# A change to a kernel

A Trainium2 kernel in raw Bass. Each change is traced through the code before it is run; then its result is given, and at the end why.

## The inputs

From the reference program:

~~~python
D_MODEL = 1024
BATCH = 1
SEQ = 256
DEPTH = 1
CONV_DIM = 512
CONV_WIDTH = 31
GLA_HEADS = 4
GLA_DK = 128
GLA_DV = 256
GLA_LOWRANK = 16
GLA_TAU = 16.0
GLA_CHUNK = 64
QK_DIM = GLA_HEADS * GLA_DK
V_DIM = GLA_HEADS * GLA_DV
N_BRANCH = 2
N_GROUPS = 4
EXPERTS_PER_GROUP = 8
N_EXPERTS = N_GROUPS * EXPERTS_PER_GROUP
TOP_K = 2
D_EXPERT = 512
EPS = 1e-6
N_MOD = 6
IN_SIZES = (2 * CONV_DIM, QK_DIM, QK_DIM, V_DIM, V_DIM, GLA_LOWRANK, N_BRANCH * D_MODEL)
IN_DIM = 2 * CONV_DIM + 2 * QK_DIM + 2 * V_DIM + GLA_LOWRANK + N_BRANCH * D_MODEL
DEPTH_2 = 2
D_MIX = D_MODEL
HEAD_DIM = 64
RWKV_WIDTH = D_MIX // 2
RWKV_HEADS = RWKV_WIDTH // HEAD_DIM
MOBA_WIDTH = D_MIX - RWKV_WIDTH
MOBA_HEADS = MOBA_WIDTH // HEAD_DIM
DECAY_LORA = 64
ICLR_LORA = 64
GATE_LORA = 128
RWKV_PROJ = 3 * RWKV_WIDTH + DECAY_LORA + ICLR_LORA + GATE_LORA
MOBA_PROJ = 3 * MOBA_WIDTH
D_PROJ = RWKV_PROJ + MOBA_PROJ
LNX_EPS = 64e-5
MOBA_BLOCK = 256
MOBA_TOPK = 3
MOBA_Q_CHUNK = 16
MEM_LEN = 256
def setup_inputs(seed=0):
    out = dict(first_inputs(seed))
    for name, value in second_inputs(seed + 1).items():
        if name != "x":
            out[name + "_2"] = value
    return out
def setup_inputs(seed=0):
    import zlib
    import numpy as np
    out = dict(_drawn_inputs(seed))
    spreads = {}
    factors = {'g_norm1': 3.083,
     'b_dw': 6.805,
     'g_conv_ln': 5.958,
     'b_conv_ln': 8.0,
     'b_conv_pw': 8.0,
     'b_a2': 8.0,
     'g_gla_norm': 5.902,
     'b_router_g': 8.0,
     'b_router_e': 8.0,
     'final_norm_g_2': 2.861,
     'ffn1_norm_g_2': 4.603,
     'mix_norm_g_2': 3.033,
     'rwkv_a0_2': 3.18,
     'rwkv_k_k_2': 4.798,
     'rwkv_k_a_2': 3.936,
     'rwkv_ln_g_2': 5.639,
     'rwkv_ln_b_2': 6.058,
     'xattn_norm_g_2': 8.0,
     'mem_norm_g_2': 8.0,
     'ffn2_norm_g_2': 5.871}
    for name, (base, spread) in spreads.items():
        noise = np.random.default_rng([zlib.crc32(name.encode()), seed]).standard_normal(out[name].shape)
        drawn = base * np.exp(spread * noise) if base else spread * noise
        out[name] = jnp.asarray(drawn.astype(out[name].dtype))
    for name, factor in factors.items():
        out[name] = (out[name] * factor).astype(out[name].dtype)
    return out
~~~

## The kernel

This version passes the check below. Parts that the changes do not touch are left out, as marked.

~~~python
import concourse.bass as bass
from concourse import mybir
import itertools
from contextlib import ExitStack
import numpy as np
F32 = mybir.dt.float32
ALU = mybir.AluOpType
ACT = mybir.ActivationFunctionType
AX = mybir.AxisListType
P = 128
SEQ = 256
D = 1024
KD = D // P
# ... lines 14 to 19 left out
GH, GDK, GDV, LOWRANK, TAU = 4, 128, 256, 16, 16.0
NG, EPG, NE, DE = 4, 8, 32, 512
DEPTH_2 = 2
W = 512
HD = 64
NH = 8
RB = 32
XH, XHD = 4, 256
# ... lines 28 to 31 left out
EYE = 0
ONES = 1
LEV = 2
UPPER = 9
UPPER_EQ = 10
# ... lines 37 to 41 left out
C_LEV = 1
# ... lines 43 to 70 left out
NDIST = 3 * P
# ... lines 72 to 111 left out
def build(nc, a, out):
    ctx = ExitStack()
    with ctx:
# ... lines 115 to 118 left out
        bank = [ctx.enter_context(nc.psum_tensor(f"bank{n}", [P, 512], F32)) for n in range(8)]
        x = sb("x", [NT, D])
        xT = sb("xT", [KD, SEQ])
        xs = sb("xs", [NT, D])
        ring = sb("ring", [SLOTS, SLOT])
        K = sb("K", [NCONST, P])
# ... lines 125 to 129 left out
        eye = K[:, EYE, :]
# ... lines 131 to 152 left out
        def flat(t):
            return t.rearrange("p a b -> p (a b)")
# ... lines 155 to 242 left out
        def gained_by_act(act, e, gain):
            for k in (0, 1, 4, 5):
                act.wait_ge(tr_full, 4 * e + (k // 2 + 1))
                nc.scalar.activation(xT[:, k, :], tr_bank(k), ACT.Copy, scale=gain[:, k:k + 1]).then_inc(xT_act, 1)
            act.wait_ge(x_ready, e - 1)
            row_sums()
        def gained_by_dve(dve, e, gain):
            for k in (2, 3, 6, 7):
                dve.wait_ge(tr_full, 4 * e + (k // 2 + 1))
                nc.vector.tensor_scalar(xT[:, k, :], tr_bank(k), gain[:, k:k + 1], None, ALU.mult).then_inc(xT_dve, 1)
# ... lines 253 to 270 left out
        AT = sb("AT", [3, GH * P], mix)
# ... lines 272 to 421 left out
        qm = sb("qm", [4, SEQ], moba)
        km = sb("km", [4, SEQ], moba)
        vm = sb("vm", [NT, W], moba)
        sm = sb("sm", [2, 384], moba)
        pmT = sb("pmT", [2, 384], moba)
# ... lines 427 to 433 left out
        mats = ExitStack()
# ... lines 435 to 442 left out
        X = pT[:, 8:12, :].rearrange("p (c a) t -> p c (a t)", c=2)
# ... lines 444 to 463 left out
        bias_dram = nc.dram_tensor("bias_by_distance", (NH, P, NDIST), F32)
# ... lines 465 to 486 left out
        at_s = sem("at_s")
        mb_sb = sem("mb_sb")
        at_max = sem("at_max")
        at_e = sem("at_e")
        at_p = sem("at_p")
        at_t = sem("at_t")
        at_tc = sem("at_tc")
        at_o = sem("at_o")
# ... lines 495 to 545 left out
        def sync1(sp):
# ... lines 547 to 553 left out
            def read(key):
# ... lines 555 to 559 left out
                elif kind == "in":
                    sp.wait_ge(proj_full, {4: 13, 5: 15}.get(n, 2 * n + 2 if n < 4 else G_R + 2 * (n - 6) + 2))
# ... lines 562 to 579 left out
            def expert_piece(e2, p):
                m, half, e = p // 4, (p // 2) % 2, p % 2
                if m < 2:
                    src = a[("w1", "w3")[m]][0, e2 + e].rearrange("(p k) n -> p k n", p=P)
                    sp.dma_start(up_rows(p), src[:, 4 * half:4 * half + 4, :]).then_inc(moe_full[p // 2], 16)
                else:
                    src = a["w2"][0, e2 + e].rearrange("(p k) n -> p k n", p=P)
                    sp.dma_start(down_rows(p), src[:, 2 * half:2 * half + 2, :]).then_inc(moe_full[p // 2], 16)
# ... lines 588 to 651 left out
        def tensor1(pe):
# ... lines 653 to 669 left out
            def ada_mm(i):
                pe.wait_ge(ada_acc, i - 3)
                pe.wait_ge(ada_taken, i - 3)
                if 6 <= i < 10:
                    hs = slice((i % 2) * 64, (i % 2) * 64 + 64)
# ... lines 675 to 752 left out
            for g in range(G_N):
                project(g)
                for kind, n in after[g]:
# ... lines 756 to 759 left out
                    else:
# ... lines 761 to 764 left out
                        for k in range(4):
                            src = cz[:, k, :] if n == 0 else zpad[:, k, 0:SEQ]
# ... lines 767 to 783 left out
            for g in range(4):
                t, hp = g // 2, g % 2
                for c in range(2):
# ... lines 787 to 789 left out
                    hs = slice(h * P, (h + 1) * P)
# ... lines 791 to 840 left out
        def scalar1(act):
# ... lines 842 to 846 left out
            for i in range(4):
# ... lines 848 to 850 left out
                nc.scalar.activation(acc[:, i % 2, :], bank[6 + i % 2][:, :], ACT.Copy).then_inc(ada_copied, 1)
# ... lines 852 to 864 left out
            nc.scalar.activation(a1T[0:LOWRANK, :], b[0:LOWRANK, 0:SEQ], ACT.Copy).then_inc(proj_act, 1)
# ... lines 866 to 879 left out
            for g in range(G_V, G_N):
                b = full(g)
                if g < G_R:
                    half = (g - G_V) // 2
                    nc.scalar.activation(v[:, (g - G_V) % 2, half * 512:(half + 1) * 512], b[:, :],
                                         ACT.Copy).then_inc(proj_act, 1)
                else:
                    m = 2 * (g - G_R)
                    dst, kind = (srT[:, m:m + 2, :], ACT.Silu) if g < G_GATES else (
                        sgT[:, m - 2 * KD // 2:m + 2 - 2 * KD // 2, :], ACT.Sigmoid)
                    nc.scalar.activation(flat(dst), b[:, :], kind).then_inc(proj_act, 1)
# ... lines 891 to 919 left out
            for t, done in enumerate((xs_act, xs_dve)):
                nc.scalar.activation(mem[:, t, :], mem[:, t, :], ACT.Copy, scale=rstd[:, t:t + 1]).then_inc(done, 1)
            act.wait_ge(bd_psum, 1)
            nc.scalar.activation(bydist[0:NH, 0:SEQ], bank[4][0:NH, 0:SEQ], ACT.Copy).then_inc(bd_ready, 1)
# ... lines 924 to 940 left out
        def vector1(dve):
# ... lines 942 to 957 left out
            def ada_take(i):
# ... lines 959 to 962 left out
                elif 6 <= i < 10:
                    hs = slice((i % 2) * 64, (i % 2) * 64 + 64)
                    nc.vector.tensor_copy(mcol[hs, (i - 2) // 2, :], bank[5][hs, 0:KD]).then_inc(ada_taken, 1)
# ... lines 966 to 989 left out
            def convolve(n):
                for tap in itertools.islice(taps, n):
                    for k in range(4):
                        src = zpad[:, k, tap:tap + SEQ]
# ... lines 994 to 1082 left out
            def accumulate(l):
# ... lines 1084 to 1090 left out
                for ch in range(2):
                    ps = bank[6 + ch][:, :].rearrange("p (h t) -> p h t", h=GH)
                    dst = AT[:, ch, :].rearrange("p (h t) -> p h t", h=GH)
# ... lines 1094 to 1117 left out
            def merge(g, bias):
# ... lines 1119 to 1127 left out
                else:
# ... lines 1129 to 1131 left out
                    dst = flat(sgT[:, m:m + 2, :])
                    nc.vector.tensor_tensor(dst, dst, t, ALU.add).then_inc(merged, 1)
# ... lines 1134 to 1165 left out
        def tensor_moe(pe):
            w = slot_w(wait_piece(pe, J1["kv", 0]), KD, 512)
            pe.wait_ge(xT_act, 2)
            def values(t, ks):
                for k in ks:
                    last = nc.tensor.matmul(bank[4 + 2 * t][:, :], gm_first[k][:, t * P:(t + 1) * P], w[:, k, :],
                                            start=(k == 0), stop=(k == KD - 1))
                if ks[-1] == KD - 1:
                    last.then_inc(kv_psum, 1)
# ... lines 1175 to 1316 left out
        def scalar_moe(act):
            def take_values(t):
                act.wait_ge(kv_psum, t + 1)
                nc.scalar.activation(v_out[:, t, 0:512], bank[4 + 2 * t][:, :], ACT.Copy).then_inc(kv_act, 1)
# ... lines 1321 to 1345 left out
        def scalar_gathered(act):
# ... lines 1347 to 1353 left out
            nc.scalar.activation(ye[:, 0, :], y[:, 0, 0:512], ACT.Copy).then_inc(ye_act, 1)
            nc.scalar.activation(whotT[:, 1, :], y[:, 0, 0:NT * P], ACT.Copy).then_inc(whotT_ready, 1)
            gathered(0)
            with act.Fori(0, PAIRS // 2) as i:
                for q in range(2):
# ... lines 1359 to 1363 left out
                    nc.scalar.activation(hTg[:, :], bank[2][:, :], ACT.Copy).then_inc(hT_ready, 1)
                    act.wait_ge(whotT_psum, n + 1)
                    nc.scalar.activation(whotT[:, q, :], bank[3][:, 0:NT * P], ACT.Copy).then_inc(whotT_ready, 1)
                    act.wait_ge(hid_down, n * 2 + 2)
                    nc.scalar.activation(ye[:, 0, :], bank[0][:, :], ACT.Copy).then_inc(ye_act, 1)
# ... lines 1369 to 1587 left out
        N_AT = NH + XH
# ... lines 1589 to 1642 left out
        def sync2(sp):
            def load(s, src, k, n):
                sp.dma_start(slot_w(s, k, n), src).then_inc(w_full[s], 16)
            def ffn(l, n):
# ... lines 1647 to 1649 left out
                for q in range(FB + N_DOWN):
# ... lines 1651 to 1656 left out
                    if q < FB:
                        dst = slot_w(s, KD, 512)
                        sp.dma_start(dst[:, :, 0:256], up[:, :, q * 256:(q + 1) * 256]).then_inc(w_full[s], 16)
# ... lines 1660 to 1713 left out
        def pool2(pool):
            norm_rstd(pool, N_FINAL)
            pool.wait_ge(x_ready, 3)
            src = bass.AP(bias_dram, P - 1, [[NDIST - 1, P], [P * NDIST, NH], [1, SEQ]])
            pool.dma_start(biasT[:, :, :], src).then_inc(bias_loaded, 16)
# ... lines 1719 to 1755 left out
        def tensor2(pe):
            def ffn(l, n):
# ... lines 1758 to 1769 left out
                def turned(g):
                    pe.wait_ge(hid_h, per_piece(f, 1, g, 1))
                    if g:
                        pe.wait_ge(ffn_copied, copied(f, "h", g - 1))
                    for c in range(2):
                        for t in range(NT):
                            last = nc.tensor.transpose(bank[3][:, c * SEQ + t * P:c * SEQ + (t + 1) * P],
                                                       hh[:, t, c * P:(c + 1) * P], eye)
                    last.then_inc(ffn_prod, 1)
                def up(g):
# ... lines 1780 to 1794 left out
                    product("P1", lambda k: xT[:, k, first], lambda k: w[:, k, gate]).then_inc(ffn_prod, 1)
                    pe.wait_ge(hid_g, sums(f, "up_weights", g))
                    product("P2", lambda k: xT[:, 4 + k, first], lambda k: w[:, 4 + k, gate]).then_inc(ffn_prod, 1)
# ... lines 1798 to 1802 left out
                    product("P4", lambda k: xT[:, 4 + k, second], T(4)).then_inc(hid_up, 1)
# ... lines 1804 to 1847 left out
            def project(l, m):
# ... lines 1849 to 1853 left out
                if m < 11:
                    s = wait_piece2(pe, J_MIX + m // 2, l)
                    w = slot_w(s, KD, 512)
                    for c in range(2):
                        col = (m % 2) * 256 + c * P
                        for k in range(KD):
                            if (m, c) == (0, 0):
                                chunk_ready(pe, l, 1, k)
                            last = nc.tensor.matmul(b[:, c * SEQ:(c + 1) * SEQ], w[:, k, col:col + P], xT[:, k, :],
                                                    start=(k == 0), stop=(k == KD - 1))
                else:
                    t = m - 11
                    for part in range(2):
                        s = wait_piece2(pe, J_MIX + 5 + part, l)
                        w = slot_w(s, KD, 512)[:, :, 256:512] if part == 0 else slot_w(s, KD, 256)
                        for k in range(KD):
                            last = nc.tensor.matmul(b[:, part * 256:(part + 1) * 256], xT[:, k, t * P:(t + 1) * P],
# ... lines 1871 to 1880 left out
            def rwkv_operands(l):
                pe.wait_ge(lo_ready, l * 2 + 2)
                pe.wait_ge(proj_dve, l * MP_DVE + (len(BY_DVE) + MP_DVE))
                for g in range(6):
# ... lines 1885 to 1887 left out
                    for c in range(2):
                        m = 2 * pair + c
                        o = bank[g][:, c * SEQ:(c + 1) * SEQ]
                        ms_ = slice(m * P, (m + 1) * P)
                        if kind == 0:
                            last = nc.tensor.matmul(o, lora[0:64, ms_], pT[0:64, 12, :], start=True, stop=True)
                        elif kind == 1:
# ... lines 1895 to 1899 left out
                for t in range(NT):
                    for m in range(4):
                        last = nc.tensor.transpose(bank[6 + t][:, m * P:(m + 1) * P],
                                                   pT[:, 8 + m, t * P:(t + 1) * P], eye)
                    last.then_inc(lora_psum, 1)
            def cross_kv(l, g, ks=range(KD)):
                if ks[0] == 0:
                    if g < 2:
                        pe.wait_ge(lora_act, l * N_LORA + (g + 1))
                    else:
                        pe.wait_ge(kv_act, kv_done(l, g - 4 if l == 0 and g >= 6 else g - 2))
                s = wait_piece2(pe, J_KV + g // 2, l)
                w = slot_w(s, KD, 512)
                if g >= 4:
                    t = g % 2
                    for k in ks:
                        last = nc.tensor.matmul(bank[g % 2][:, :], gm[:, k, t * P:(t + 1) * P], w[:, k, :],
                                                start=(k == 0), stop=(k == KD - 1))
                else:
                    for c in range(2):
                        m = 2 * (g % 2) + c
                        for k in range(KD):
                            last = nc.tensor.matmul(bank[g % 2][:, c * SEQ:(c + 1) * SEQ], w[:, k, m * P:(m + 1) * P],
                                                    gm[:, k, :], start=(k == 0), stop=(k == KD - 1))
                if ks[-1] == KD - 1:
                    last.then_inc(kv_psum, 1)
# ... lines 1926 to 1930 left out
            def mats(l, idx, es=(0, 1)):
                c0, c1 = slice(0, P), slice(P, SEQ)
                def f(name, m, c, rows_):
                    if name == "R2":
                        return R2[rows_, m, :]
                    if name == "KK2":
                        return KK2[rows_, m, :]
                    t = {"B": aT, "KK": kk}.get(name)
                    if t is not None:
                        return t[rows_, m, c]
                    return pT[rows_, m + (4 if name == "K" else 0), c]
                if idx == 2:
                    pe.wait_ge(bonus_ready, l + 1)
                elif idx in MAT_AFTER:
                    by, done = MAT_AFTER[idx]
                    if by == "act":
                        pe.wait_ge(mat_act, l * N_MACT + done)
                    else:
                        pe.wait_ge(mat_dve, l * N_MDVE + done)
                lhs, lc_, rhs, rc_ = MATS[idx]
                if idx in (1, 3):
                    pe.wait_ge(mat_dve, l * N_MDVE + (idx + 3 + es[0]))
                    for e in es:
                        rows_ = slice(e * HD, (e + 1) * HD)
                        for m in range(4):
                            last = nc.tensor.matmul(mat_bank(idx, e)[:, m * P:(m + 1) * P],
                                                    f(lhs, m, (c0, c1)[lc_], rows_), f(rhs, m, (c0, c1)[rc_], rows_),
                                                    start=True, stop=True)
                        last.then_inc(mat_full, 1)
                    return
                for m in range(4):
                    for e in range(2):
                        rows_ = slice(e * HD, (e + 1) * HD)
                        last = nc.tensor.matmul(mat_bank(idx, e)[:, m * P:(m + 1) * P],
                                                f(lhs, m, (c0, c1)[lc_], rows_), f(rhs, m, (c0, c1)[rc_], rows_),
                                                start=True, stop=True)
# ... lines 1967 to 1999 stand in the diff
                pe.wait_ge(fac_ready, l + 1)
# ... lines 2001 to 2026 stand in the diff
                mats(l, 7)
                pe.wait_ge(mb_oc, (l + 1) * 2)
                pe.wait_ge(kv_act, (l + 1) * 8)
                def hcols(h):
                    return slice(h * HD, (h + 1) * HD)
                def blockwise(b, lhs, rhs, ch):
                    for h in range(NH):
                        for r in (low, high):
                            last = nc.tensor.matmul(b[r, hcols(h)], lhs[r, ch, hcols(h)], rhs[r, ch, hcols(h)],
                                                    start=True, stop=True)
                    return last
                for n in range(1, 6):
                    q = l * N_INV + 2 * (n - 1)
                    for ch in range(2):
# ... lines 2041 to 2044 left out
                        blockwise(bank[2 * ch], Lt, X, ch).then_inc(inv_p, 1)
                    for idx in ((10,), (11,), (12,), (4, 8), (5, 9))[n - 1]:
                        mats(l, idx)
# ... lines 2048 to 2053 left out
                vs = [slice((2 * (h % 4) + h // 4) * HD, (2 * (h % 4) + h // 4 + 1) * HD) for h in range(NH)]
                first, cross_, second = slice(0, P), slice(P, 2 * P), slice(2 * P, 3 * P)
                for ch in range(2):
                    pe.wait_ge(inv_xs, l * N_INV + 8 + ch + 1)
                    for h in range(NH):
                        last = nc.tensor.matmul(bank[2 * ch][low, hcols(h)], Loff[high, ch, hcols(h)],
                                                X[high, ch, hcols(h)], start=True, stop=True)
                    last.then_inc(u_psum, 1)
                mats(l, 13)
# ... lines 2063 to 2067 left out
                for ch in range(2):
                    pe.wait_ge(u_taken, l * N_U + ch + 1)
                    pe.wait_ge(inv_ys, l * N_INV + 8 + ch + 1)
                    for h in range(NH):
                        last = nc.tensor.matmul(bank[2 * ch + 1][low, hcols(h)], Y[low, ch, hcols(h)],
                                                Loff[low, ch, hcols(h)], start=True, stop=True)
# ... lines 2074 to 2080 left out
                def solve(ch, b):
                    for h in range(NH):
                        nc.tensor.matmul(b[low, hcols(h)], XA[:, ch, hcols(h)], RH[:, ch, hcols(h)],
                                         start=True, stop=True)
                        last = nc.tensor.matmul(b[high, hcols(h)], X[:, ch, hcols(h)], RH[:, ch, hcols(h)],
                                                start=True, stop=True)
                    last.then_inc(u_psum, 1)
                def outputs(ms_, kind):
                    for m in ms_:
                        for ch in range(2):
                            for e in range(2):
                                h = 4 * e + m
                                o = bank[m // 2][(low, high)[e], (m % 2) * SEQ:(m % 2 + 1) * SEQ]
# ... lines 2094 to 2122 left out
            def mixer_out(l, half, ks):
                s = wait_piece2(pe, J_MIXOUT + half, l)
                w = slot_w(s, KD, 512)
                for t in range(NT):
                    for k in ks:
                        last = nc.tensor.matmul(bank[4 + 2 * half + t][:, :], xT[:, k, t * P:(t + 1) * P],
                                                w[:, k, :], start=(k == 4), stop=(k == 3))
                    if ks[-1] == 3:
# ... lines 2131 to 2145 left out
            def cross_attention(l):
# ... lines 2147 to 2158 left out
                def scores(h):
                    if h == 0:
                        pe.wait_ge(kv_loaded, (l + 1) * 32)
                    pe.wait_ge(xq_act, l * 4 + (h + 1))
                    if h >= 2:
                        pe.wait_ge(at_e, l * N_AT + (NH + h - 1))
                    for t in range(NT):
                        for c in range(2):
                            last = nc.tensor.matmul(bank[4 + h % 2][:, t * SEQ:(t + 1) * SEQ],
                                                    qx[:, 2 * h + c, t * P:(t + 1) * P], kx[:, 2 * h + c, :],
                                                    start=(c == 0), stop=(c == 1))
                    last.then_inc(at_s, 1)
                def turned(h):
                    pe.wait_ge(at_p, l * N_AT + (NH + h + 1))
                    if h >= 2:
                        pe.wait_ge(at_tc, l * N_AT + (NH + h - 1))
                    for t in range(NT):
                        for m in range(2):
                            last = nc.tensor.transpose(bank[6 + h % 2][:, m * SEQ + t * P:m * SEQ + (t + 1) * P],
                                                       sx[:, h % 2, t * SEQ + m * P:t * SEQ + (m + 1) * P], eye)
                    last.then_inc(at_t, 1)
                def values(h):
                    pe.wait_ge(at_tc, l * N_AT + (NH + h + 1))
                    for c in range(2):
                        for m in range(2):
                            last = nc.tensor.matmul(bank[h][:, c * SEQ:(c + 1) * SEQ],
                                                    vx[:, m, h * XHD + c * P:h * XHD + (c + 1) * P],
                                                    pxT[:, h % 2, m * SEQ:(m + 1) * SEQ],
                                                    start=(m == 0), stop=(m == 1))
                    last.then_inc(at_o, 1)
# ... lines 2189 to 2241 left out
        def scalar2(act, st):
            def ffn(l, n):
# ... lines 2244 to 2249 left out
                def copy(dst, src):
                    nc.scalar.activation(dst, src, ACT.Copy).then_inc(ffn_copied, 1)
                def silu(t, src):
                    nc.scalar.activation(fs[:, t, :], src, ACT.Silu, scale=rstd[:, t:t + 1]).then_inc(hid_silu, 1)
                def turned(g):
                    act.wait_ge(ffn_prod, prod(f, "turned", g))
                    copy(fh[:, g, :], bank[3][:, :])
# ... lines 2257 to 2263 left out
                for g in range(1, FB):
# ... lines 2265 to 2268 left out
                    turned(g - 1)
# ... lines 2270 to 2274 left out
                turned(FB - 1)
                for n_, name in enumerate(("P1", "P5")):
                    act.wait_ge(ffn_prod, prod(f, name))
                    copy(flat(part[:, 2 * n_:2 * n_ + 2, :]), bank[BANK_OF[name]][:, :])
            def take_spread(l, where):
                act.wait_ge(r_psum, l + 1)
                nc.scalar.activation(R[:, :], where[:, 0:SEQ], ACT.Copy).then_inc(r_ready, 1)
            def mixer(l):
# ... lines 2283 to 2285 left out
                for k in range(4):
                    st(nc.scalar.activation(kk[:, k, :], pT[:, 4 + k, :], ACT.Copy,
# ... lines 2288 to 2293 left out
                for m in range(11, 13):
                    act.wait_ge(proj_full, l * MP + (G_N + m + 1))
                    nc.scalar.activation(vm[:, m - 11, :], bank[m % 8][:, :], ACT.Copy,
# ... lines 2297 to 2307 left out
                for g in range(6):
# ... lines 2309 to 2316 left out
                    else:
                        last = nc.scalar.activation(flat(gT[:, 2 * pair:2 * pair + 2, :]), bank[g][:, :], ACT.Copy)
                    last.then_inc(lora_act, 1)
                for t in range(NT):
                    act.wait_ge(lora_psum, l * N_LORA + (t + 7))
                    nc.scalar.activation(vt[:, t, :], bank[6 + t][:, :], ACT.Copy).then_inc(lora_act, 1)
# ... lines 2323 to 2328 left out
                def expo(h):
                    act.wait_ge(at_max, l * N_AT + (h + 1))
                    o = 4 * (h % 2)
                    nc.scalar.activation(sm[:, h % 2, 0:P], sm[:, h % 2, 0:P], ACT.Exp,
                                         bias=small[:, 8 + o:9 + o], accum_out=small[:, 16 + o:17 + o])
                    nc.scalar.activation(sm[:, h % 2, P:384], sm[:, h % 2, P:384], ACT.Exp,
                                         bias=small[:, 9 + o:10 + o],
                                         accum_out=small[:, 17 + o:18 + o]).then_inc(at_e, 1)
                def take_kv(g):
                    act.wait_ge(kv_psum, kv_done(l, g))
                    dst = flat(k_out[:, 2 * g:2 * g + 2, :]) if g < 4 else v_out[:, g % 2, (g // 2 - 2) * 512:
                                                                                 (g // 2 - 1) * 512]
                    nc.scalar.activation(dst, bank[g % 2][:, :], ACT.Copy).then_inc(kv_act, 1)
                for g in range(3):
# ... lines 2343 to 2361 stand in the diff
                        act.wait_ge(k_stored, (l + 1) * 16)
                        act.wait_ge(v_stored, (l + 2) * 16)
                    for e in range(2):
                        act.wait_ge(mat_full, mat_done(l, idx, e))
                        dst = four(Noff, e) if idx == 4 else four((Luk, Mrb, Mrk)[idx - 5], e)[:, :, P:2 * P]
                        nc.scalar.activation(dst, heads4(mat_bank(idx, e)[:, :]), ACT.Copy).then_inc(mat_act, 1)
                def take_u(nth, dst, src, scale=1.0):
                    act.wait_ge(u_psum, l * N_U + nth)
                    nc.scalar.activation(dst, src, ACT.Copy, scale=scale).then_inc(u_taken, 1)
                low = slice(0, HD)
                for ch in range(2):
                    act.wait_ge(inv_xs, l * N_INV + 8 + ch + 1)
                    nc.scalar.activation(XA[low, ch, :], X[low, ch, :], ACT.Copy)
                    take_u(ch + 1, Loff[low, ch, :], bank[2 * ch][low, :], -1.0)
                take_u(3, RH[:, 0, :], bank[4][:, :], -1.0)
                for ch in range(2):
                    take_u(ch + 4, X[low, ch, :], bank[2 * ch + 1][low, :])
# ... lines 2379 to 2381 left out
                for n in range(2):
                    act.wait_ge(yy_psum, l * 2 + n + 1)
                    nc.scalar.activation(flat(xT[:, 2 * n:2 * n + 2, :]), bank[n][:, :], ACT.Copy).then_inc(yy_taken, 1)
                for n in range(2):
                    act.wait_ge(gn_xc, l * 2 + (n + 1))
                    nc.scalar.activation(xs[:, 0, n * 512:(n + 1) * 512], flat(xT[:, 2 * n:2 * n + 2, :]),
                                         ACT.Square).then_inc(gn_sq, 1)
                for n in range(2):
                    act.wait_ge(heads_psum, l * N_HEADS + (n + 7))
                    st(nc.scalar.activation(xs[:, 1, n * 512:(n + 1) * 512], bank[2 + n][:, :], ACT.Ln,
                                            scale=1.0 / HD, bias=lnx_eps[:, 0:1]))
# ... lines 2393 to 2396 left out
                for k in range(4):
                    act.wait_ge(gn_norm, l * 2 + (k // 2 + 1))
                    last = nc.scalar.activation(xT[:, k, :], xT[:, k, :], ACT.Identity,
# ... lines 2400 to 2403 left out
            def cross(l):
                gained_by_act(act, l * 4 + 6, column(lc, C2, "xattn_g"))
                for g in range(4):
                    act.wait_ge(xq_psum, l * 4 + (g + 1))
                    nc.scalar.activation(flat(qx[:, 2 * g:2 * g + 2, :]), bank[g][:, :], ACT.Copy,
                                         scale=XHD ** -0.5).then_inc(xq_act, 1)
                act.wait_ge(rstd_ready, l * 4 + 7)
                def expo(h):
                    act.wait_ge(at_max, l * N_AT + (NH + h + 1))
                    if h >= 2:
                        act.wait_ge(at_t, l * N_AT + (NH + h - 1))
                    for t in range(NT):
                        ts = slice(t * SEQ, (t + 1) * SEQ)
                        o = 4 * (h % 2) + t
                        last = nc.scalar.activation(sx[:, h % 2, ts], bank[4 + h % 2][:, ts], ACT.Exp,
                                                    bias=xsm[:, o:o + 1], scale=rstd[:, t:t + 1],
                                                    accum_out=xsm[:, o + 2:o + 3])
                    last.then_inc(at_e, 1)
                def out(h):
                    act.wait_ge(at_o, l * N_AT + (NH + h + 1))
                    nc.scalar.activation(flat(xT[:, 2 * h:2 * h + 2, :]), bank[h][:, :], ACT.Copy).then_inc(xa_oc, 1)
                expo(0)
                for h in range(XH):
                    if h + 1 < XH:
                        expo(h + 1)
                    if h == 2:
                        out(1)
                    act.wait_ge(at_t, l * N_AT + (NH + h + 1))
                    if h >= 2:
                        act.wait_ge(at_o, l * N_AT + (NH + h - 1))
                    nc.scalar.activation(pxT[:, h % 2, :], bank[6 + h % 2][:, :], ACT.Copy).then_inc(at_tc, 1)
                    if h == 1:
                        out(0)
                    elif h == 2:
                        act.wait_ge(out_psum, xo_done(l, "P1"))
                        nc.scalar.activation(flat(part[:, 0:2, :]), bank[XO_BANK["P1"]][:, :], ACT.Copy).then_inc(xa_oc, 1)
# ... lines 2440 to 2448 left out
        def vector2(dve, st):
            def ffn(l, n):
# ... lines 2451 to 2457 left out
                x11, x12, x21, x22 = (xT[:, 4 * b:4 * b + 4, t * P:(t + 1) * P] for t in range(NT) for b in range(2))
# ... lines 2459 to 2596 left out
            def mixer(l):
# ... lines 2598 to 2622 left out
                for m in range(7, 11):
                    t, n = (qm, m - 7) if m < 9 else (km, m - 9)
                    take(m, t[:, 2 * n:2 * n + 2, :], HD ** -0.5 if m < 9 else None)
# ... lines 2626 to 2630 left out
                for m in range(4):
                    for ch in range(2):
                        cs = slice(ch * P, (ch + 1) * P)
# ... lines 2634 to 2674 left out
                def logits(h):
                    dve.wait_ge(at_s, l * N_AT + (h + 1))
                    b = bank[4 + h % 2]
                    o = 8 + 4 * (h % 2)
                    st(nc.vector.tensor_tensor(sm[:, h % 2, 0:P], b[:, 0:P], biasT[:, h, P:SEQ], ALU.add))
                    nc.vector.tensor_tensor(sm[:, h % 2, P:384], b[:, P:384], biasT[:, h, :],
                                            ALU.add).then_inc(mb_sb, 1)
                    dve.wait_ge(mb_sb, l * NH + (h + 1))
                    nc.vector.tensor_reduce(small[:, o:o + 1], sm[:, h % 2, 0:P], AX.X, ALU.max, negate=True)
                    nc.vector.tensor_reduce(small[:, o + 1:o + 2], sm[:, h % 2, P:384], AX.X, ALU.max,
                                            negate=True).then_inc(at_max, 1)
                def probs(h):
                    dve.wait_ge(at_e, l * N_AT + (h + 1))
                    o = 16 + 4 * (h % 2)
                    st(nc.vector.reciprocal(small[:, o + 2:o + 4], small[:, o:o + 2]))
                    st.sync()
                    st(nc.vector.tensor_scalar(sm[:, h % 2, 0:P], sm[:, h % 2, 0:P], small[:, o + 2:o + 3], None,
                                               ALU.mult))
                    nc.vector.tensor_scalar(sm[:, h % 2, P:384], sm[:, h % 2, P:384], small[:, o + 3:o + 4], None,
                                            ALU.mult).then_inc(at_p, 1)
                def blk(n):
                    return blocks[:, n, :].unsqueeze(1).to_broadcast([P, NH, HD])
                def eight(t, ch):
                    return t[:, ch, :].rearrange("p (h t) -> p h t", t=HD)
                def diagonal(idx, e, dst, mask):
                    ch = idx // 2
                    src = heads4(mat_bank(idx, e)[:, :])
                    d = eight(dst, ch)
                    dve.wait_ge(mat_full, mat_done(l, idx, e))
                    for r, c in ((slice(0, HD), slice(0, HD)), (slice(HD, P), slice(HD, P))):
                        last = nc.vector.tensor_tensor(d[r, 4 * e:4 * e + 4, :], src[r, :, c],
                                                       blocks[r, mask, :].unsqueeze(1).to_broadcast([HD, 4, HD]),
                                                       ALU.mult)
                    if mask == C_LOWER:
                        r = slice(HD, P)
                        last = nc.vector.tensor_copy(eight(Loff, ch)[r, 4 * e:4 * e + 4, :], src[r, :, 0:HD])
                    last.then_inc(mat_dve, 1)
                def masked(idx):
                    dst, at, mask = {8: (Luk, 0, UPPER), 9: (Luk, 2, UPPER), 10: (Mrb, 0, UPPER_EQ),
# ... lines 2714 to 2717 left out
                    for e in range(2):
                        dve.wait_ge(mat_full, mat_done(l, idx, e))
                        nc.vector.tensor_tensor(four(dst, e)[:, :, at * P:(at + 1) * P],
                                                heads4(mat_bank(idx, e)[:, :]),
                                                K[:, mask, :].unsqueeze(1).to_broadcast([P, 4, P]),
                                                ALU.mult).then_inc(mat_dve, 1)
                def inverse_start(ch):
                    dve.wait_ge(mat_dve, l * N_MDVE + 2 * ch + 6)
                    st(nc.vector.tensor_tensor(eight(Y, ch), eight(Lt, ch), blk(C_LEVT), ALU.mult))
                    st(nc.vector.tensor_tensor(eight(X, ch), blk(C_EYE), eight(X, ch), ALU.subtract))
                    st.sync()
                    nc.vector.tensor_tensor(eight(Y, ch), blk(C_EYE), eight(Y, ch), ALU.subtract).then_inc(inv_init, 1)
# ... lines 2730 to 2742 stand in the diff
                                                           flat(pT[:, 8 + 2 * n:10 + 2 * n, :]), ALU.mult)
                        last.then_inc(bonus_ready, 1)
                        dve.wait_ge(fac_ready, l + 1)
                        dve.wait_ge(bonus_ready, l + 1)
# ... lines 2747 to 2757 stand in the diff
                        dve.wait_ge(inv_p, q + ch + 1)
                        nc.vector.tensor_tensor(eight(Pm, ch),
                                                bank[2 * ch][:, :].rearrange("p (h t) -> p h t", t=HD),
                                                blk(C_LEV + n), ALU.mult).then_inc(inv_pm, 1)
                    masked((10, 11, 12, 8, 9)[n - 1])
                    if n == 5:
                        nc.vector.memset(XA[HD:P, :, :], 0.0)
                    if n == 1:
                        dve.wait_ge(inv_init, l * 2 + 2)
                    else:
                        dve.wait_ge(inv_xs, q)
                        dve.wait_ge(inv_ys, q)
                    for ch in range(2):
                        dve.wait_ge(inv_x, q + ch + 1)
                        nc.vector.tensor_tensor(X[:, ch, :], X[:, ch, :], bank[2 * ch][:, :],
# ... lines 2773 to 2777 left out
                for n in range(2):
                    dve.wait_ge(heads_psum, l * N_HEADS + (n + 5))
                    t = flat(xT[:, 2 * n:2 * n + 2, :])
                    nc.vector.scalar_tensor_tensor(out=t, in0=bank[n][:, :], scalar=-1.0 / HD, in1=t,
                                                   op0=ALU.mult, op1=ALU.add).then_inc(gn_xc, 1)
                for n in range(2):
                    dve.wait_ge(gn_rs, l * 2 + (n + 1))
                    t = flat(xT[:, 2 * n:2 * n + 2, :])
                    nc.vector.tensor_tensor(t, t, xs[:, 1, n * 512:(n + 1) * 512], ALU.mult).then_inc(gn_norm, 1)
                for n in range(2):
                    dve.wait_ge(gn_aff, l * 2 + (n + 1))
                    t = xT[:, 2 * n:2 * n + 2, :]
# ... lines 2790 to 2793 left out
            def cross(l):
# ... lines 2795 to 2807 left out
                def maxima(h):
                    dve.wait_ge(at_s, l * N_AT + (NH + h + 1))
                    o = 4 * (h % 2)
                    st(nc.vector.tensor_reduce(xsm[:, o:o + 2],
                                               bank[4 + h % 2][:, :].rearrange("p (t m) -> p t m", t=NT),
                                               AX.X, ALU.max, negate=True))
# ... lines 2814 to 2816 left out
                def probs(h):
                    dve.wait_ge(at_e, l * N_AT + (NH + h + 1))
                    o = 4 * (h % 2)
                    st(nc.vector.reciprocal(xsm[:, 8 + o:10 + o], xsm[:, o + 2:o + 4]))
                    st.sync()
                    for t in range(NT):
                        s_ = sx[:, h % 2, t * SEQ:(t + 1) * SEQ]
                        last = nc.vector.tensor_scalar(s_, s_, xsm[:, 8 + o + t:9 + o + t], None, ALU.mult)
                    last.then_inc(at_p, 1)
                maxima(0)
                for h in range(XH):
                    if h + 1 < XH:
                        maxima(h + 1)
                    probs(h)
                x11, x12, x21, x22 = (xT[:, 4 * b:4 * b + 4, t * P:(t + 1) * P] for t in range(NT) for b in range(2))
# ... lines 2832 to 2836 left out
                def add(dst, a_, b_):
                    return nc.vector.tensor_tensor(dst, a_, b_, ALU.add)
                def to_x(t, half, src):
                    xs_ = x[:, t, half * 512:(half + 1) * 512]
                    return add(xs_, xs_, src)
# ... lines 2842 to 2961 left out
~~~

## The check

Each version is built for the chip and then run in the instruction-level simulator with its race detector on. The run must end, and the outputs must be finite and agree with the reference within bounds. A version can fail by a data race, a semaphore race, a deadlock, NaN or inf, wrong values, a read of memory that it has not written, or a refusal by the build. The simulator fills memory that was never written with NaN and refuses most reads of bytes that still belong to an earlier tile.

## Change 1, to the kernel above

~~~diff
--- before.py
+++ after.py
@@ -1967,33 +1967,39 @@
                         if m == 3:
                             last.then_inc(mat_full, 1)
             def moba_attention(l):
-                def scores(h):
-                    r = slice((h % 2) * 64, (h % 2) * 64 + 64)
-                    if h >= 2:
-                        pe.wait_ge(mb_sb, l * NH + (h - 1))
-                    b = bank[4 + h % 2]
-                    nc.tensor.matmul(b[:, 0:P], qm[r, h // 2, 0:P], km[r, h // 2, 0:P], start=True, stop=True)
-                    nc.tensor.matmul(b[:, P:384], qm[r, h // 2, P:SEQ], km[r, h // 2, :],
-                                     start=True, stop=True).then_inc(at_s, 1)
-                def turned(h):
-                    pe.wait_ge(at_p, l * N_AT + (h + 1))
-                    if h >= 2:
-                        pe.wait_ge(at_tc, l * N_AT + (h - 1))
-                    b = bank[6 + h % 2]
-                    for c, (dst, src) in enumerate(((0, 0), (P, P), (2 * P, 2 * P))):
-                        last = nc.tensor.transpose(b[:, dst:dst + P], sm[:, h % 2, src:src + P], eye)
-                    last.then_inc(at_t, 1)
-                def values(h):
-                    pe.wait_ge(at_tc, l * N_AT + (h + 1))
-                    r = slice((h % 2) * 64, (h % 2) * 64 + 64)
-                    o = bank[2 + h // 4][r, ((h // 2) % 2) * SEQ:((h // 2) % 2 + 1) * SEQ]
-                    hs = slice(h * 64, (h + 1) * 64)
-                    nc.tensor.matmul(o, vm[:, 0, hs], pmT[:, h % 2, 0:SEQ], start=True, stop=False)
-                    nc.tensor.matmul(o[:, P:SEQ], vm[:, 1, hs], pmT[:, h % 2, SEQ:384],
-                                     start=False, stop=True).then_inc(at_o, 1)
+                def half(h):
+                    return slice((h % 2) * HD, (h % 2) * HD + HD)
+                def scores(p):
+                    if p:
+                        pe.wait_ge(mb_sb, l * NH + 2 * p)
+                    heads = (2 * p, 2 * p + 1)
+                    for h in heads:
+                        nc.tensor.matmul(bank[4 + h % 2][:, 0:P], qm[half(h), p, 0:P], km[half(h), p, 0:P],
+                                         start=True, stop=True)
+                    for h in heads:
+                        nc.tensor.matmul(bank[4 + h % 2][:, P:384], qm[half(h), p, P:SEQ], km[half(h), p, :],
+                                         start=True, stop=True).then_inc(at_s, 1)
+                def turned(p):
+                    pe.wait_ge(at_p, l * N_AT + (2 * p + 2))
+                    if p:
+                        pe.wait_ge(at_tc, l * N_AT + 2 * p)
+                    for h in (2 * p, 2 * p + 1):
+                        for c in range(3):
+                            last = nc.tensor.transpose(bank[6 + h % 2][:, c * P:(c + 1) * P],
+                                                       sm[:, h % 2, c * P:(c + 1) * P], eye)
+                        last.then_inc(at_t, 1)
+                def values(p):
+                    pe.wait_ge(at_tc, l * N_AT + (2 * p + 2))
+                    heads = (2 * p, 2 * p + 1)
+                    o = bank[2 + p // 2][:, (p % 2) * SEQ:(p % 2 + 1) * SEQ]
+                    for h in heads:
+                        nc.tensor.matmul(o[half(h), :], vm[:, 0, h * HD:(h + 1) * HD], pmT[:, h % 2, 0:SEQ],
+                                         start=True, stop=False)
+                    for h in heads:
+                        nc.tensor.matmul(o[half(h), P:SEQ], vm[:, 1, h * HD:(h + 1) * HD], pmT[:, h % 2, SEQ:384],
+                                         start=False, stop=True).then_inc(at_o, 1)
                 pe.wait_ge(lora_act, (l + 1) * N_LORA)
                 scores(0)
-                scores(1)
                 cross_kv(l, 1)
                 bonus(l)
                 cross_kv(l, 2)
@@ -2001,26 +2007,27 @@
                 mats(l, 0)
                 mats(l, 2)
                 cross_kv(l, 3)
-                low, high = range(0, 4), range(4, KD)
+                quarters = [range(n, n + 2) for n in range(0, KD, 2)]
                 if l == 0:
-                    fill = {0: [(6, low)], 1: [(6, range(4, 6))], 2: [(6, range(6, KD))], 3: [(7, range(0, 2))],
-                            4: [(7, range(2, 4))], 5: [(7, range(4, 6))], 6: [(7, range(6, KD))]}
+                    fill = [((6 + p // 2, quarters[2 * (p % 2)]), (6 + p // 2, quarters[2 * (p % 2) + 1]))
+                            for p in range(NH // 2)]
                 else:
-                    fill = {0: [(4, low), (4, high)], 1: [(5, low)], 2: [(5, high)], 3: [(6, low)], 4: [(6, high)],
-                            5: [(7, low)], 6: [(7, high)]}
-                for h in range(NH):
-                    if h == 0:
+                    fill = [((4 + p, range(0, 4)), (4 + p, range(4, KD))) for p in range(NH // 2)]
+                for p in range(NH // 2):
+                    if p == 0:
                         pe.wait_ge(mat_dve, l * N_MDVE + 4)
-                    turned(h)
-                    if h + 2 < NH:
-                        scores(h + 2)
-                    if h == 4:
+                    turned(p)
+                    if p < NH // 2 - 1:
+                        scores(p + 1)
+                    if 0 < p < 3:
+                        mats(l, 2 * p - 1, (1,))
+                    cross_kv(l, *fill[p][0])
+                    if p == 2:
                         pe.wait_ge(mat_dve, l * N_MDVE + 8)
-                    values(h)
-                    for g, ks in fill.get(h, ()):
-                        cross_kv(l, g, ks)
-                    if h < 4:
-                        mats(l, 1 + 2 * (h // 2), (h % 2,))
+                    values(p)
+                    cross_kv(l, *fill[p][1])
+                    if p < 2:
+                        mats(l, 2 * p + 1, (0,))
             def rwkv_heads(l):
                 low, high = slice(0, HD), slice(HD, P)
                 mats(l, 6)
@@ -2343,19 +2350,24 @@
                     take_kv(g)
                 expo(0)
                 take_kv(3)
-                for h in range(NH):
-                    if h + 1 < NH:
-                        expo(h + 1)
-                    act.wait_ge(at_t, l * N_AT + (h + 1))
-                    if h >= 2:
-                        act.wait_ge(at_o, l * N_AT + (h - 1))
-                    nc.scalar.activation(pmT[:, h % 2, :], bank[6 + h % 2][:, 0:384], ACT.Copy).then_inc(at_tc, 1)
-                    if h % 2 and (l or h > 3):
-                        take_kv(4 + h // 2)
-                    if h % 4 == 3:
-                        act.wait_ge(at_o, l * N_AT + (h + 1))
-                        m = 4 + 2 * (h // 4)
-                        nc.scalar.activation(flat(xT[:, m:m + 2, :]), bank[2 + h // 4][:, :],
+                expo(1)
+                for p in range(NH // 2):
+                    for h in (2 * p, 2 * p + 1):
+                        act.wait_ge(at_t, l * N_AT + (h + 1))
+                        if p:
+                            act.wait_ge(at_o, l * N_AT + (h - 1))
+                        nc.scalar.activation(pmT[:, h % 2, :], bank[6 + h % 2][:, 0:384], ACT.Copy).then_inc(at_tc, 1)
+                    if p < NH // 2 - 1:
+                        expo(2 * p + 2)
+                        expo(2 * p + 3)
+                    if l:
+                        take_kv(4 + p)
+                    elif p % 2:
+                        take_kv(6 + p // 2)
+                    if p % 2:
+                        act.wait_ge(at_o, l * N_AT + (2 * p + 2))
+                        m = 4 + 2 * (p // 2)
+                        nc.scalar.activation(flat(xT[:, m:m + 2, :]), bank[2 + p // 2][:, :],
                                              ACT.Copy).then_inc(mb_oc, 1)
                 for idx in (6, 7, 4, 5):
                     if idx == 4:
@@ -2730,13 +2742,11 @@
                 dve.wait_ge(bias_loaded, 16)
                 dve.wait_ge(mem_loaded, 64)
                 logits(0)
-                for h in range(NH):
-                    if h + 1 < NH:
-                        if h >= 1:
-                            dve.wait_ge(at_t, l * N_AT + h)
-                        logits(h + 1)
-                    probs(h)
-                    if h == 0:
+                logits(1)
+                for p in range(NH // 2):
+                    probs(2 * p)
+                    probs(2 * p + 1)
+                    if p == 0:
                         for n in range(2):
                             dve.wait_ge(heads_psum, l * N_HEADS + (n + 3))
                             last = nc.vector.tensor_tensor(flat(bon[:, 2 * n:2 * n + 2, :]), bank[6 + n][:, :],
@@ -2747,11 +2757,15 @@
                         for ch in range(2):
                             for e in range(2):
                                 diagonal(2 * ch, e, Lt, C_LOWER)
-                    elif h <= 4:
-                        ch, e = (h - 1) // 2, (h - 1) % 2
-                        diagonal(2 * ch + 1, e, X, C_LEV)
-                        if e == 1:
-                            inverse_start(ch)
+                    if p < NH // 2 - 1:
+                        dve.wait_ge(at_t, l * N_AT + (2 * p + 2))
+                        logits(2 * p + 2)
+                        logits(2 * p + 3)
+                    if 0 < p < 3:
+                        diagonal(2 * p - 1, 1, X, C_LEV)
+                        inverse_start(p - 1)
+                    if p < 2:
+                        diagonal(2 * p + 1, 0, X, C_LEV)
                 for n in range(1, 6):
                     q = l * N_INV + 2 * (n - 1)
                     for ch in range(2):
~~~

### Trace

1. The hunks, in the diff's order.
 - PE `moba_attention`: heads go in pairs `p`. `scores(p)` writes banks 4 and 5, `turned(p)` banks 6 and 7, `values(p)` bank 2 or 3. Semaphores: `mb_sb`, `at_s`, `at_p`, `at_tc`, `at_t`, `at_o`. The second `scores` call goes.
 - PE fill loop: 4 trips. `cross_kv` pieces (banks 0 and 1) come before and after `values`; `mats` 1 and 3 move; `mat_dve` waits are at `p == 0` and `p == 2`.
 - ACT loop: `expo(1)` comes after `take_kv(3)`. Each trip makes two `pmT` copies, then, where the trip has them, two `expo`, `take_kv` and the `xT` copy from bank 2 or 3, in that order.
 - DVE start: `logits(1)` comes early; `probs(2p)` and `probs(2p+1)` precede the `p == 0` block that raises `bonus_ready`.
 - DVE tail: `at_t` wait, two `logits`, and `diagonal`/`inverse_start` reordered.

2. PE scores. Does pairing break a PSUM rule? For p=0 the issues are bank 4 cols 0:128, bank 5 cols 0:128, bank 4 cols 128:384, bank 5 cols 128:384. Even heads read rows 0:64 and odd heads rows 64:128, so the two row tiles write different banks. The Trainium skill's PSUM page warns against different row tiles in one bank, and that does not occur. Each matmul is its own start/stop group, so a cleared bit costs nothing. For p=1 the wait is `mb_sb` ≥ l*NH+2, the count after `logits(0)` and `logits(1)`, which read both banks; `h % 2` picks the bank in reader and writer alike.

3. PE values. Two groups are now open in one bank: even start, odd start, even add, odd add. Does the odd start clear the even bits? `o[half(h), :]` puts even heads on partitions 0:64 (quadrants 0 and 1) and odd heads on 64:128 (quadrants 2 and 3). The PSUM page says groups in different quadrants of one bank are independent on trn2, so the even bits survive. For p=1, columns 256:512 of bank 2 are written after p=0's groups have ended. No fault.

4. Fill coverage at l=0. p=0 gives (6, 0..1), (6, 2..3); p=1 gives (6, 4..5), (6, 6..7); p=2 and p=3 do the same for 7. `ks[0] == 0` and `ks[-1] == KD - 1` are each met once per group. ACT's `take_kv(6 + p // 2)` at p=1 and p=3 takes 6 and 7. At l=1 the groups are 4+p, with `take_kv(4 + p)`. The counts agree.

5. `mats` 1 and 3 wait for `mat_dve` at idx+3+e: 4, 5, 6, 7. On DVE, p=0 gives four diagonals, then `diagonal(1, 0)` makes 5; p=1 gives `diagonal(1, 1)` making 6, then `diagonal(3, 0)` making 7; p=2 gives `diagonal(3, 1)` making 8. PE issues (1, e0) at the end of p=0, (1, e1) and (3, e0) in p=1, and (3, e1) in p=2 before its wait for 8. This chain is consistent by itself.

6. The DVE start is next, since an added wait now precedes a semaphore that PE needs. The DVE order is `logits(0)`, `logits(1)`, `probs(0)`, `probs(1)`, then the bonus multiply with `last.then_inc(bonus_ready, 1)`. `probs(1)` begins with `dve.wait_ge(at_e, l * N_AT + (h + 1))`, that is at_e ≥ 2 at l=0. Before the change only `probs(0)`, needing at_e ≥ 1, stood ahead of that increment.

7. Who raises at_e to 2? Each mixer `expo` adds 1. ACT's order is `expo(0)`, `take_kv(3)`, `expo(1)`. So `expo(1)` sits behind `take_kv(3)`, which waits `act.wait_ge(kv_psum, kv_done(l, g))` with g=3. ACT's stream is in order, so it cannot pass that wait. The cross-attention `expo` adds to at_e only later in the layer.

8. Who raises kv_psum for group 3? `cross_kv(l, 3)`, through its closing `last.then_inc(kv_psum, 1)`. PE's order is `scores(0)`, `cross_kv(l, 1)`, `bonus(l)`, `cross_kv(l, 2)`, the `fac_ready` wait, `mats(l, 0)`, `mats(l, 2)`, `cross_kv(l, 3)`. Inside `mats`, `if idx == 2:` gives `pe.wait_ge(bonus_ready, l + 1)`. PE cannot reach `cross_kv(l, 3)` until DVE raises `bonus_ready`.

9. Could `kv_done(l, 3)` be met before `cross_kv(l, 3)`? Its body is left out, and at l=0 `tensor_moe` also increments `kv_psum` for the value groups. But `take_kv(3)` copies `bank[1]`, which `cross_kv(l, 3)` writes, and the passing kernel has no other wait there to protect the copy; a lower threshold would have raced in that kernel. So the wait needs group 3's increment.

10. The circle: DVE in `probs(1)` waits at_e = 2 from ACT's `expo(1)`; ACT in `take_kv(3)` waits for PE's `cross_kv(l, 3)`; PE in `mats(l, 2)` waits for `bonus_ready`; DVE raises `bonus_ready` only after `probs(1)`. Does `mats(l, 2)` have another source? The printed lines show only this increment of `bonus_ready`, at `p == 0`. In the old order `probs(0)` needed only `expo(0)`, which precedes `take_kv(3)`, so the old chain was open.

11. Remaining places. The ACT copy of pair p waits `at_o` ≥ h-1: for h=2 that is 1 and for h=3 it is 2, each guarding its `pmT` slot. `logits(2p+2)` waits `at_t` 2p+2, so both `sm` slots have been transposed. PE's `turned(0)` writes banks 6 and 7 after `mat_dve` ≥ 4, behind the bonus multiply that read them. New operands have the old shapes. No other fault shows.

12. Weighing: the pairing of banks, quadrants and counts holds, but the three-engine circle of steps 6 to 10 is independent of timing and is met at l=0, the first trip. Forecast: PE, ACT and DVE wait on each other and the run never ends.

Verdict before the run: it deadlocks (chance of passing: 3 in 100).

### Result

The version deadlocked.

~~~text
DeadlockException: Deadlock detected!
simulate(): machine quiescent with 54 timeline(s) still parked — deadlock:
  core 0 I-10020: parked on SemWait { wait: SyncWait { sync_type: semaphore, id: 217, ant_name: Some("at_e"), wait_mode: sem_ge_imm, wait_value: Some(2), wait_reg: None }, receive_overhead_ns: 7 }
  core 0 I-292: parked on SemWait { wait: SyncWait { sync_type: semaphore, id: 245, ant_name: Some("kv_psum"), wait_mode: sem_ge_imm, wait_value: Some(6), wait_reg: None }, receive_overhead_ns: 0 }
  core 0 I-2958: parked on SemWait { wait: SyncWait { sync_type: semaphore, id: 242, ant_name: Some("bonus_ready"), wait_mode: sem_ge_imm, wait_value: Some(1), wait_reg: None }, receive_overhead_ns: 29 }
[cut]
~~~

## Trying a fix

Steps 6 to 10 found this circle: `at_e` waiting for 2 is DVE's `probs(1)`, `kv_psum` for 6 is ACT's `take_kv(3)` (two value groups plus four), and `bonus_ready` for 1 is PE's `mats(l, 2)`. The rest is cut. Hoisting `expo(1)` keeps the paired `probs`.

~~~diff
--- before.py
+++ after.py
@@ -2350,6 +2350,6 @@
                     take_kv(g)
                 expo(0)
+                expo(1)
                 take_kv(3)
-                expo(1)
                 for p in range(NH // 2):
                     for h in (2 * p, 2 * p + 1):
~~~

`expo(1)` needs only `at_max` 2, from `logits(1)` after `scores(0)`, both ahead of the circle; `at_e` then reaches 2 and `bonus_ready` follows. No count or buffer changes. In the later pairs each `expo` already precedes its `take_kv`, and the `mat_dve` steps 5 to 8 match. The remaining risk is a fault hidden by the early deadlock, such as the two groups open in one bank in `values` or a left-out ring release. Chance of passing: 88 in 100.

The patched version passed the check.

The pass confirms that the circle is gone and that no hidden fault shows in the simulator; the patched version was not run on a chip. It does not single out any hunk of the pairing as proven. The patch cures the fault and keeps the pairs. It puts `expo(1)` ahead of `take_kv(3)`. Moving `probs(1)` behind the `bonus_ready` increment is another place to mend, which no run tried.

## Why change 1 failed

An in-order engine must not wait ahead of an increment that the producer of its wait needs, even through other engines. Before the change, `probs(0)` was the only `probs` call ahead of the bonus multiply, and `expo(0)` served it ahead of `take_kv(3)`.

A chip would be harmed too (not run): the code's own waits form the circle, and the Trainium skill's page on debugging hangs lists an unsatisfiable set of semaphore waits as a cause.

The trace in hindsight. Steps 6 to 10 decided it, and they hold.

Step 9 inferred the threshold of `take_kv(3)`, since the body of `kv_done` is left out. The printed value 6 supports it: at l = 0, `tensor_moe` can supply 2 increments, from t = 0 and t = 1, and groups 0 to 3 supply 4 (the call for group 0 is likely in a left-out line), so 2 + 4 = 6 needs group 3.

The step 10 question about another source of `bonus_ready` is settled as well, since the wait for 1 never ended. The pass of the patched version supports steps 2 to 5 and 11, in the simulator only. The trace named no second fault, and the run showed none.

To carry over. When a change regroups or reorders work, as in this pairing of heads, list each wait that moves ahead of an increment, such as the second `probs` ahead of `bonus_ready`. Follow its producer through the in-order stream of the other engine to see whether anything before that producer needs the delayed increment, directly or through further engines.
